# A change to a kernel

A Trainium2 kernel in raw Bass. Each change is traced through the code before it is run; then its result is given, and at the end why.

## The inputs

From the reference program:

~~~python
D_MODEL = 1024
BATCH = 1
SEQ = 512
DEPTH = 1
CHUNK = 64
N_MEM = 256
HEAD_DIM = 64
FOX_HEADS = 8
CHUNK_HEADS = 8
FOX_WIDTH = FOX_HEADS * HEAD_DIM
CHUNK_WIDTH = CHUNK_HEADS * HEAD_DIM
IN_COLS = 3 * FOX_WIDTH + FOX_HEADS + 3 * CHUNK_WIDTH
Q_BLOCK = 128
LEFT_CHUNKS = 8
REL_CLIP = 128
NUM_REL = CHUNK + REL_CLIP
MEM_HEADS = 4
MEM_HEAD_DIM = D_MODEL // MEM_HEADS
D_FF = -(-8 * D_MODEL // 768) * 256
EPS = 1e-6
NEG_INF = -1e30
N_MIXERS = 3
ATTN_GROUPS = ((128, 1), (512, 4), (2048, 16))
ATTN_N_GROUPS = len(ATTN_GROUPS)
ATTN_HEADS_PER_GROUP = 8
ATTN_HEAD_DIM = 64
ATTN_BLOCK = 128
ATTN_GROUP_WIDTH = ATTN_HEADS_PER_GROUP * ATTN_HEAD_DIM
ATTN_IN_WIDTH = ATTN_N_GROUPS * 3 * ATTN_GROUP_WIDTH
CONV_CHANNELS = D_MODEL
CONV_WIDTH = 31
HGRN_EXPAND = 128
HGRN_HEADS = D_MODEL // HGRN_EXPAND
HGRN_KEY_DIM = HGRN_HEADS * HGRN_EXPAND
HGRN_HEAD_V = D_MODEL // HGRN_HEADS
HGRN_VALUE_DIM = HGRN_HEADS * HGRN_HEAD_V
HGRN_CHUNK = 64
FFN_HIDDEN = 2816
def setup_inputs(seed=0):
    out = dict(first_inputs(seed))
    for name, value in second_inputs(seed + 1).items():
        if name != "x":
            out[name + "_2"] = value
    return out
def setup_inputs(seed=0):
    import zlib
    import numpy as np
    out = dict(_drawn_inputs(seed))
    spreads = {}
    factors = {'mixer_norm_2': 8.0,
     'ffn_norm_2': 6.859,
     'attn_q_gain_2': 8.0,
     'attn_k_gain_2': 8.0,
     'ffn_conv_b_2': 7.098}
    for name, (base, spread) in spreads.items():
        noise = np.random.default_rng([zlib.crc32(name.encode()), seed]).standard_normal(out[name].shape)
        drawn = base * np.exp(spread * noise) if base else spread * noise
        out[name] = __import__('jax').numpy.asarray(drawn.astype(out[name].dtype))
    for name, factor in factors.items():
        out[name] = (out[name] * factor).astype(out[name].dtype)
    return out
~~~

## The kernel

This version passes the check below. Parts that the changes do not touch are left out, as marked.

~~~python
import concourse.bass as bass
from concourse import mybir
from contextlib import ExitStack
S = 512
D = 1024
KT = D // 128
N_MEM = 256
HEADS = 8
HW = 512
N_REL = 192
D_FF = 2816
FT = D_FF // 128
IN_COLS = 3080
EPS = 1e-6
NEG = -1e30
# ... lines 16 to 24 stand in the diff
    ("ffn_up", 22, 2, 2, "dve"), ("ffn_down", 11, 1, 0, ""),
    ("dil_in", 18, 2, 2, "dve"), ("dil_out", 2, 4, 4, "dve"),
    ("conv_up", 22, 2, 2, "dve"), ("conv_down", 11, 1, 0, ""),
]
class Gemm:
    def __init__(self, name, chunks, signals, tiles, freed_by, chunk0, signal0, freed0):
        self.name, self.chunks, self.signals, self.tiles = name, chunks, signals, tiles
        self.freed_by, self.chunk0, self.signal0, self.freed0 = freed_by, chunk0, signal0, freed0
        self.signal_end = signal0 + chunks * signals
        self.freed_end = freed0 + chunks * tiles
def plan():
    gemms, chunk, signal, freed = {}, 0, 0, {"act": 0, "dve": 0, "": 0}
    for name, n, signals, tiles, by in GEMMS:
        gemms[name] = Gemm(name, n, signals, tiles, by, chunk, signal, freed[by])
        chunk, signal, freed[by] = chunk + n, signal + n * signals, freed[by] + n * tiles
    return gemms, chunk
class Chunk:
    def __init__(self, gemm, i, per, o):
        at = gemm.chunk0 + o
        self.gemm, self.i, self.o, self.slot_o = gemm, i, o, o % 2
        self.c, self.g = i * per + o, i * per + at
        self.slot, self.next_slot = at % 2, (at + 1) % 2
        self.next_loads = i * (per // 2 * 32) + ((at + 1) // 2 * 32 + 32)
        self.before = i * (per * gemm.signals) + (gemm.signal0 + o * gemm.signals)
        self.freed = i * (per * gemm.tiles) + (gemm.freed0 + o * gemm.tiles)
        self.first = isinstance(i, int) and self.g == 0
        self.first_of_gemm = isinstance(i, int) and self.c == 0
        self.second_of_gemm = isinstance(i, int) and self.c == 1
        self.last_of_gemm = isinstance(i, int) and self.c == gemm.chunks - 1
        self.last = self.last_of_gemm and gemm.name == GEMMS[-1][0]
def over_chunks(eng, gemm, body, peel=0, tail=0):
    odd = gemm.chunks % 2
    tail = tail or (odd and gemm.chunks > 1)
    if odd:
        body(Chunk(gemm, 0, 2, 0))
    for t in range(peel):
        for s in range(2):
            body(Chunk(gemm, t, 2, s + odd))
    turns = gemm.chunks // 2 - peel - tail
    if turns > 0:
        with eng.Fori(0, turns) as i:
            for s in range(2):
                body(Chunk(gemm, i, 2, s + odd + 2 * peel))
    for t in range(tail):
        for s in range(2):
            body(Chunk(gemm, turns + peel + t, 2, s + odd))
def pool_splits(ch):
    return ch.gemm.name == "dil_in" or (
        ch.gemm.name in ("mem_q", "ffn_up", "conv_up") and (ch.first_of_gemm or ch.second_of_gemm))
def two_blocks_kernel(nc, A, out):
    F, R = mybir.dt.float32, mybir.dt.float32r
    ALU, ACT, AX = mybir.AluOpType, mybir.ActivationFunctionType, mybir.AxisListType
    ds = bass.ds
    G, TOTAL = plan()
# ... lines 79 to 103 left out
    with ctx:
        def sb(name, shape, dt=F):
            return ctx.enter_context(nc.sbuf_tensor(name, shape, dt))
        def sem(name):
            return ctx.enter_context(nc.semaphore(name))
# ... lines 109 to 111 left out
        a_hi = sb("a_hi", [128, KT, S], R)
        a_lo = sb("a_lo", [128, KT, S], R)
        x_t = sb("x_t", [128, KT, S])
        arena = sb("arena", [128, 21504])
        work = sb("work", [128, 3072])
        masks = sb("masks", [128, 896], R)
        ident = sb("ident", [128, 128])
# ... lines 119 to 121 left out
        ones = sb("ones", [128, 128])
        mean_head = sb("mean_head", [128, 128])
        std = sb("std", [128, S])
# ... lines 125 to 127 left out
        rstd = sb("rstd", [128, S])
        mix_gain = sb("mix_gain", [128, KT])
        vec = sb("vec", [128, 3 * 128])
        gate_bias = sb("gate_bias", [8, 1])
        eps = sb("eps", [128, 1])
        x_sq = sb("x_sq", [128, 4])
        x_std = sb("x_std", [128, 4])
        x_rstd = sb("x_rstd", [128, 4])
# ... lines 136 to 152 left out
        ps = ctx.enter_context(nc.psum_tensor("ps", [128, 8, 512], F))
        rel_dram = nc.dram_tensor("rel_dram", [HEADS, 640], F, kind="Internal").ap()
        def region(start, *shape):
            n = 1
            for d in shape:
                n *= d
            ap = arena[:, start:start + n]
            if len(shape) == 2:
                ap = ap.rearrange("p (a b) -> p a b", b=shape[1])
            return ap
        def slots(start, n, width):
            return work[:, start:start + n * width].rearrange("p (a b) -> p a b", b=width)
        def flat(start, n):
            return arena[:, ds(start, n)]
        def pair_of_hidden(c):
            return flat(c * (2 * S), 2 * S).rearrange("p (a n) -> p a n", a=2)
        QK_1, V_1, REL, HEADS_1, Y_1, MEM_K, MEM_V, MEM_Q, V_2 = (
            0, 8192, 12288, 16384, 4096, 0, 2048, 8192, 12288)
        v_1 = region(8192, 8, HW)
        rel = region(12288, HEADS, S)
        rel_rows = arena[0:HEADS, 12288:12288 + 640]
        rel_back = region(16384, HEADS, S)
        rel_pad = region(0, 2, S)
        causal_made = region(20864, 128)
# ... lines 177 to 183 stand in the diff
        mem_v = region(2048, 2, D)
        mem_q_pad = region(12288, 4, S)
        hidden = region(0, FT, S)
        y_ffn = region(12288, KT, S)
        gate_act = region(16384, 2, S)
        conv = region(17408, 4, S)
        up = region(19456, 4, S)
        v_2 = region(12288, 12, HW)
# ... lines 192 to 194 left out
        decay = masks[:, 0:512]
# ... lines 196 to 203 left out
        square_sum = slots(4 * S, 1, S)[:, 0, :]
        diagonal = slots(5 * S, 1, S)[:, 0, :]
        eps_mean = square_sum
        x_squares = {"mem_pre": y_1, "ffn_pre": y_1, "mixer_2": y_ffn, "ffn_2": y_ffn}
        vec_rows = region(20480, 3, 128)
        raw_loaded = [sem("raw_loaded_0"), sem("raw_loaded_1")]
        weights_hi = sem("weights_hi")
        weights_split = sem("weights_split")
        tile_done = sem("tile_done")
# ... lines 213 to 220 stand in the diff
        out_stored = sem("out_stored")
        const_step, const_ready, mask_step, mask_ready = (
            sem("const_step"), sem("const_ready"), sem("mask_step"), sem("mask_ready"))
        vec_cleared, vec_turned, vec_ready = sem("vec_cleared"), sem("vec_turned"), sem("vec_ready")
        gate_step, decay_ready = sem("gate_step"), sem("decay_ready")
        rel_row, rel_ready, rel_padded = sem("rel_row"), sem("rel_ready"), sem("rel_padded")
        bias_open = sem("bias_open")
        scores_done, max_done, probs_done, turned, turned_read, values_done, recip_done, heads_done = (
            sem(n) for n in ("scores_done", "max_done", "probs_done", "turned", "turned_read",
                             "values_done", "recip_done", "heads_done"))
        q_padded = sem("q_padded")
        packed_hi, packed_lo = sem("packed_hi"), sem("packed_lo")
        pad_cleared, pad_1_cleared, pad_2_cleared = sem("pad_cleared"), sem("pad_1_cleared"), sem("pad_2_cleared")
        row_step, heads_scaled = sem("row_step"), sem("heads_scaled")
        silu_done, gate_scaled, up_scaled = sem("silu_done"), sem("gate_scaled"), sem("up_scaled")
        rows_free = {n: sem(f"rows_free_{n}") for n in ("ffn_up", "conv_up")}
        x_added = {n: sem(f"x_added_{n}") for n in ("mix_post", "mem_post", "ffn_post")}
        hidden_written, hidden_hi, hidden_split = sem("hidden_written"), sem("hidden_hi"), sem("hidden_split")
# ... lines 239 to 245 left out
        x_block2, x_final = sem("x_block2"), sem("x_final")
        freed_down, down_done = sem("freed_down"), [sem("down_done_1"), sem("down_done_2")]
        out_turned, out_copied = sem("out_turned"), sem("out_copied")
        class Norm:
            def __init__(self, n, more):
                self.sq, self.added, self.sum, self.std, self.inverse, self.spread = (
                    sem(f"{n}_{s}") for s in ("sq", "added", "sum", "std", "inverse", "spread"))
                self.value, self.rstd, self.hi, self.ready = (
                    sem(f"{n}_{s}") if s in more else None for s in ("value", "rstd", "hi", "ready"))
        norms = {n: Norm(n, ("value",)) for n in ("mix_post", "mem_post", "ffn_post")}
        norms.update({n: Norm(n, ("rstd", "hi", "ready")) for n in ("mem_pre", "ffn_pre", "mixer_2", "ffn_2")})
        class Turn:
            def __init__(self, turned, hi, read, before):
                self.turned, self.hi, self.read, self.before = turned, hi, read, before
        turns = {n: Turn(*(sem(f"{n}_{s}") for s in ("turned", "hi", "read")), 0) for n in ("x", "xs", "mem", "mix")}
        mix = turns["mix"]
        turns["memo"] = Turn(mix.turned, mix.hi, mix.read, KT)
        turns["dil"] = Turn(mix.turned, mix.hi, mix.read, 2 * KT)
# ... lines 264 to 269 stand in the diff
        def in_order_of(name, tile):
            return tile.rearrange("p (j r) -> p j r", r=4) if name == "mixer_2" else tile
        def vcol(name, k):
            return vec[:, ds(k + VEC[name], 1)]
        class Units:
# ... lines 275 to 289 left out
            def turned(self, u):
# ... lines 291 to 439 left out
        def _(sp):
# ... lines 441 to 459 left out
            def load_vectors():
# ... lines 461 to 472 left out
                for name, key in (("q_gain", "attn_q_gain_2"), ("k_gain", "attn_k_gain_2")):
                    for half in range(2):
                        at = VEC[name]
# ... lines 476 to 495 left out
        def _(pool):
            pool.memset(ident[:, :], 0.0).then_inc(const_step, 1)
            pool.memset(causal_made, 0.0).then_inc(const_step, 1)
            pool.memset(sel_col[:, :], 0.0).then_inc(const_step, 1)
            pool.memset(ones[:, :], 1.0).then_inc(const_ready, 1)
            for n in ("mix_post", "mem_post", "ffn_post"):
                pool.sem_inc(norms[n].added, CREDIT)
            pool.memset(decay.bitcast(F), 0.0).then_inc(const_ready, 1)
            pool.wait_ge(const_step, 3)
            pool.affine_select(out=ident[:, :], in_=ident[:, :], compare_op=ALU.not_equal, fill=1.0,
                               base=0, pattern=[[-1, 128]], channel_multiplier=1).then_inc(const_ready, 1)
            pool.affine_select(out=causal_made, in_=causal_made, compare_op=ALU.is_ge, fill=NEG,
                               base=0, pattern=[[-1, 128]], channel_multiplier=1).then_inc(const_ready, 1)
            pool.affine_select(out=sel_col[:, :], in_=sel_col[:, :], compare_op=ALU.not_equal, fill=-1.0,
                               base=0, pattern=[[-1, HEADS]], channel_multiplier=1).then_inc(const_step, 1)
            pool.wait_ge(const_step, 4)
            pool.affine_select(out=sel_col[:, :], in_=sel_col[:, :], compare_op=ALU.not_equal, fill=-1.0,
                               base=-32, pattern=[[-1, HEADS]], channel_multiplier=1).then_inc(const_ready, 1)
# ... lines 514 to 520 stand in the diff
            pool.tensor_copy(rel, rel_back[:, :, ::-1]).then_inc(rel_row, 1)
            pool.wait_ge(rel_row, 3)
            pool.memset(rel[0:64, :, S - 64:S], NEG).then_inc(rel_ready, 1)
            pool.wait_ge(rel_ready, 1)
            for b in range(2):
# ... lines 526 to 558 left out
            def split_lo(ch):
                pool.wait_ge(weights_split, ch.g + (1 + CREDIT))
                pool.wait_ge(weights_hi, ch.g + 2)
                pool.tensor_tensor(w_lo[:, ch.next_slot, :], raw[:, ch.next_slot, :],
                                   w_hi[:, ch.next_slot, :].bitcast(F), ALU.subtract).then_inc(weights_split, 1)
# ... lines 564 to 606 left out
        def _(act):
            def split_hi(ch):
                act.wait_ge(raw_loaded[ch.next_slot], ch.next_loads)
                if not ch.first:
                    act.wait_ge(tile_done, ch.before)
                act.activation(w_hi[:, ch.next_slot, :], raw[:, ch.next_slot, :], ACT.Copy).then_inc(weights_hi, 1)
            def load_root(n):
                act.activation(ahead_of_root[:, n:n + 1], eps[:, :], ACT.Sqrt)
# ... lines 615 to 636 left out
            def turned_hi(turn, tiles, gain, columns):
                for f in range(tiles):
                    act.wait_ge(turn.turned, turn.before + f + 1)
                    act.activation(columns(a_hi, f), ps[:, 4 + f % 4, :].rearrange("p (r j) -> p r j", r=4),
                                   ACT.Identity, scale=1.0 if gain is None else gain(f)).then_inc(turn.hi, 1)
# ... lines 642 to 644 left out
            def tiles_out(name, write, norm=None, split_ahead=False):
                def body(ch):
                    if not (split_ahead and ch.first_of_gemm) and not (split_ahead == 2 and ch.second_of_gemm):
                        split_hi(ch)
                    for j in range(2):
                        act.wait_ge(tile_done, ch.before + (j + 1))
                        if norm is not None:
                            tile = 2 * ch.c + j
                            act.wait_ge(norm.added, tile + (CREDIT - 3))
                            act.activation(squares[:, 2 * ch.o + j, :], ps[:, 2 * ch.o + j, :], ACT.Square)\
                               .then_inc(norm.sq, 1)
                        write(ch, j, ps[:, (ch.o * 2 + j) % 4, :]).then_inc(freed["act"], 1)
                over_chunks(act, G[name], body, peel=int(bool(split_ahead)))
            def feature_tiles(dst, first=0, tokens=S):
                return lambda ch, j, src: act.activation(
                    arena[:, ds(ch.c * (2 * tokens) + (dst + (first + j) * tokens), tokens)], src[:, 0:tokens], ACT.Copy)
            def token_tiles_out(name, write, blocks, split_ahead=False):
                def body(ch):
                    if not split_ahead or ch.o >= 2:
                        split_hi(ch)
                    if ch.o % 2:
                        for b in range(blocks):
                            if b % (blocks // 2) == 0:
                                act.wait_ge(tile_done, ch.before + (b // (blocks // 2) + 1))
                            write(ch, b, ps[:, (ch.o // 2 * blocks + b) % 4, :]).then_inc(freed["act"], 1)
                over_chunks(act, G[name], body, peel=int(bool(split_ahead)))
            def exps(units, p, u):
# ... lines 672 to 681 left out
                act.activation(units.probs(u), units.scores(u), ACT.Exp, bias=neg_max[:, u % 4:u % 4 + 1],
                               accum_out=row_sum[:, u % 4:u % 4 + 1]).then_inc(probs_done, 1)
# ... lines 684 to 690 left out
            def dilated_lead(p, u):
# ... lines 692 to 699 left out
                for a, cols in DILATED.halves(u):
                    last = act.activation(DILATED.probs(u)[:, cols], DILATED.scores(u)[:, cols], ACT.Exp,
                                          bias=stats[:, 0, a, i:i + 1], accum_out=stats[:, 1, a, i:i + 1])
# ... lines 703 to 711 left out
            def dilated_attention():
                load_exp()
                act.wait_ge(pad_2_cleared, 1)
                act.wait_ge(freed["dve"], CREDIT + G["dil_in"].freed0 + 28)
                for half in range(2):
                    DILATED.pad(act, 0, half)
                act.wait_ge(tile_done, G["dil_in"].signal_end - 2)
                for step in range(3):
                    packed[0].hi(act, 0, step)
                act.wait_ge(tile_done, G["dil_in"].signal_end)
                for step in range(3):
                    packed[1].hi(act, 0, step)
                DILATED.pipeline(act, lead=dilated_lead)
                joint_ratio(DILATED.pairs - 1, 1)
            act.sem_inc(freed["act"], CREDIT)
            act.sem_inc(probs_done, CREDIT)
            act.dma_start(mix_gain[:, :], A["g_mix_pre"][0].rearrange("(k p) -> p k", p=128),
# ... lines 729 to 778 stand in the diff
                               scale=vcol("mem_kv_pre", f)).then_inc(turns["mem"].hi, 1)
            attention(FOX)
            attention(CHUNKED)
            tiles_out("mem_k", feature_tiles(MEM_K, tokens=N_MEM))
            split_hi(Chunk(G["mem_v"], 0, 2, 0))
            act.wait_ge(heads_done, CREDIT + 64)
            for b in range(4):
                for half in range(2):
# ... lines 787 to 789 left out
                    act.activation(squares[:, n % 4, :], heads_1[:, b, half * HW:(half + 1) * HW], ACT.Square,
                                   accum_out=row_sq[:, n:n + 1]).then_inc(row_step, 1)
# ... lines 792 to 794 left out
            act.activation(row_std[:, :], row_sq[:, :], ACT.Sqrt, scale=1.0 / HW, bias=eps[:, :]).then_inc(row_step, 1)
# ... lines 796 to 921 left out
        def _(dve):
            def split_lo(ch):
                if pool_splits(ch):
                    return
                if ch.gemm.name in ("mem_q", "ffn_up", "dil_out", "conv_up"):
                    dve.wait_ge(weights_split, ch.g + (1 + CREDIT))
                dve.wait_ge(weights_hi, ch.g + 2)
                dve.tensor_tensor(w_lo[:, ch.next_slot, :], raw[:, ch.next_slot, :],
                                  w_hi[:, ch.next_slot, :].bitcast(F), ALU.subtract).then_inc(weights_split, 1)
# ... lines 931 to 991 left out
            def turned_lo(turn, tiles, gain, columns):
                for f in range(tiles):
                    dve.wait_ge(turn.hi, turn.before + f + 1)
                    src = ps[:, 4 + f % 4, :].rearrange("p (r j) -> p r j", r=4)
                    hi = columns(a_hi, f).bitcast(F)
                    if gain is None:
                        dve.tensor_tensor(columns(a_lo, f), src, hi, ALU.subtract).then_inc(turn.read, 1)
                    else:
                        dve.scalar_tensor_tensor(out=columns(a_lo, f), in0=src, scalar=gain(f), in1=hi,
                                                 op0=ALU.mult, op1=ALU.subtract).then_inc(turn.read, 1)
            def splits(name, split_ahead=False):
                done = lambda ch: (split_ahead and ch.first_of_gemm) or (split_ahead == 2 and ch.second_of_gemm)
                over_chunks(dve, G[name], lambda ch: None if done(ch) else split_lo(ch), peel=int(bool(split_ahead)))
# ... lines 1005 to 1085 left out
            def dilated_attention():
# ... lines 1087 to 1091 left out
                def whole_lo(f):
                    dve.wait_ge(turns["dil"].hi, 2 * KT + f + 1)
                    strided = lambda a: a[:, 4 + f, :].rearrange("p (j r) -> p r j", r=4)
                    dve.tensor_tensor(strided(a_lo), dil_half_1[:, f % 2, :].rearrange("p (r j) -> p r j", r=4),
                                      strided(a_hi).bitcast(F), ALU.subtract).then_inc(turns["dil"].read, 1)
# ... lines 1097 to 1102 left out
            dve.memset(eps[:, :], EPS).then_inc(const_ready, 1)
# ... lines 1104 to 1107 left out
            dve.sem_inc(weights_split, CREDIT)
            dve.sem_inc(freed["dve"], CREDIT)
            dve.sem_inc(hidden_written, CREDIT)
            dve.sem_inc(dil_rstd, CREDIT)
            dve.sem_inc(sum_ready, JOINT)
# ... lines 1113 to 1161 stand in the diff
                dve.tensor_tensor_reduce(out=slots(0, 4, S)[:, n, :], in0=mem_tok[:, n, :], in1=mem_tok[:, n, :],
                                         scale=1.0, scalar=0.0, op0=ALU.mult, op1=ALU.add,
                                         accum_out=mem_sq[:, n:n + 1]).then_inc(mem_step, 1)
            dve.wait_ge(mem_step, 4)
# ... lines 1166 to 1168 left out
            dve.reciprocal(mem_rstd[:, :], mem_std[:, :]).then_inc(mem_step, 1)
            dve.wait_ge(mem_step, 7)
            for n in range(4):
                dve.tensor_scalar(mem_tok[:, n, :], mem_tok[:, n, :], mem_rstd[:, n // 2:n // 2 + 1], None,
                                  ALU.mult).then_inc(mem_scaled, 1)
            splits("chunk_v")
            dve.wait_ge(pad_1_cleared, 1)
            dve.wait_ge(freed["act"], CREDIT + G["fox_qk"].freed_end)
            for half in range(2):
                pad(FOX, 0, half)
            for f in range(KT):
                dve.wait_ge(turns["mem"].hi, f + 1)
                dve.scalar_tensor_tensor(out=a_lo[:, f, 0:N_MEM], in0=ps[:, 4 + f % 4, 0:N_MEM],
                                         scalar=vcol("mem_kv_pre", f), in1=a_hi[:, f, 0:N_MEM].bitcast(F),
                                         op0=ALU.mult, op1=ALU.subtract).then_inc(turns["mem"].read, 1)
            dve.wait_ge(freed["act"], CREDIT + G["chunk_v"].freed_end)
# ... lines 1185 to 1191 left out
            dve.reciprocal(row_rstd[:, :], row_std[:, :]).then_inc(row_step, 1)
# ... lines 1193 to 1319 left out
            def convolved(ch):
# ... lines 1321 to 1330 left out
                for j in range(2):
                    u, src = conv[:, 2 * ch.slot_o + j, :], up[:, 2 * ch.slot_o + j, :]
# ... lines 1333 to 1352 left out
        def _(pe):
            def three(dst, stationary, moving, start, stop, across=False):
                (s_hi, s_lo), (m_hi, m_lo) = stationary, moving
                pe.matmul(dst, s_hi, m_hi, start=start, stop=False, skip_group_check=across)
                pe.matmul(dst, s_hi, m_lo, start=False, stop=False, skip_group_check=across)
                return pe.matmul(dst, s_lo, m_hi, start=False, stop=stop, skip_group_check=across)
            def weights(slot, k_tiles):
                return tuple(w[:, slot, :].rearrange("p (k n) -> p k n", k=k_tiles) for w in (w_hi, w_lo))
            def enter(name, previous):
                if previous and G[previous].freed_by:
                    pe.wait_ge(freed[G[previous].freed_by], CREDIT + G[previous].freed_end)
            def chunk_ready(ch):
                pe.wait_ge(weights_split, ch.g + 1 + CREDIT)
            def feature_chunk(ch, bank0, tokens=S, tiles=2, k_tiles=KT):
                first = KT - k_tiles
                by = ch.gemm.freed_by
                chunk_ready(ch)
# ... lines 1370 to 1375 stand in the diff
                                     (a_hi[:, first + k, 0:tokens], a_lo[:, first + k, 0:tokens]), k == 0, k == k_tiles - 1)
                        if ch.second_of_gemm and ch.gemm.name in deferred and j == 1 and k == 3:
                            spread(norms[deferred[ch.gemm.name]])
                        if ch.last_of_gemm and ch.gemm.name in post_norm and j == 1 and k == 6:
                            summed_but_last(norms[post_norm[ch.gemm.name]])
                    last.then_inc(tile_done, 1)
                    if ch.second_of_gemm and ch.gemm.name in deferred and j == 0:
                        norm = norms[deferred[ch.gemm.name]]
                        pe.wait_ge(norm.added, 1)
                        by_token(square_sum, True, True).then_inc(norm.sum, 1)
            deferred = {"mem_q": "mem_pre", "ffn_up": "ffn_pre", "conv_up": "ffn_2"}
            post_norm = {"mix_out": "mix_post", "mem_o": "mem_post"}
            def closing(ch):
                chunk_ready(ch)
                whi, wlo = weights(ch.slot, KT)
                for k in range(KT):
                    for j in range(2):
                        if k == 0:
                            pe.wait_ge(freed[ch.gemm.freed_by], ch.freed + (j + 1))
                        cols = slice(j * 128, j * 128 + 128)
                        last = three(ps[:, 2 * ch.slot_o + j, :], (whi[:, k, cols], wlo[:, k, cols]),
                                     (a_hi[:, k, :], a_lo[:, k, :]), k == 0, k == KT - 1, across=True)
                        if k == KT - 1:
                            last.then_inc(tile_done, 1)
                    if k == 1:
                        last.then_inc(rows_free[ch.gemm.name], 1)
            def opening(ch, ready, after=None, tiles=2, k_tiles=KT, before=0):
                chunk_ready(ch)
                whi, wlo = weights(ch.slot, k_tiles)
                for k in range(k_tiles):
                    pe.wait_ge(ready, before + k + 1)
                    for j in range(tiles):
                        if k == 0:
                            pe.wait_ge(freed[ch.gemm.freed_by], ch.freed + (j + 1))
                        cols = slice(j * 128, j * 128 + 128)
                        at = KT - k_tiles + k
                        last = three(ps[:, j, :], (whi[:, k, cols], wlo[:, k, cols]), (a_hi[:, at, :], a_lo[:, at, :]),
                                     k == 0, k == k_tiles - 1, across=True)
                        if k == k_tiles - 1:
# ... lines 1415 to 1431 stand in the diff
                whi, wlo = weights(ch.slot, 4)
# ... lines 1433 to 1438 stand in the diff
                        last = three(ps[:, banks[b], :], (a_hi[:, at, tok], a_lo[:, at, tok]), (whi[:, k, :], wlo[:, k, :]),
                                     at == 0, at == KT - 1, across=True)
                    if second and b % (blocks // 2) == blocks // 2 - 1:
                        last.then_inc(tile_done, 1)
                    if between and b == 0:
                        between()
                if not second:
                    last.then_inc(tile_done, 2)
            def token_major(name, previous, blocks=4, peel=0):
                enter(name, previous)
                def body(ch):
                    token_chunk(ch, blocks, [(ch.o // 2 * blocks + b) % 4 for b in range(blocks)],
                                lambda b: ch.freed + (b + 1))
                over_chunks(pe, G[name], body, peel)
            def down(name, previous, base, after=None):
                def body(ch):
                    chunk_ready(ch)
                    pe.wait_ge(hidden_split, ch.c + (base + 1))
                    whi, wlo = weights(ch.slot, 2)
                    done = down_done[int(base > 0)]
                    for j in (4, 5, 6, 7, 0, 1, 2, 3) if ch.first_of_gemm else range(8):
                        if ch.first_of_gemm and j == 0:
                            enter(name, previous)
                        for k in range(2):
                            cols = slice(j * 128, j * 128 + 128)
                            at = 2 * (ch.o % 2) + k
                            last = three(ps[:, j, :], (whi[:, k, cols], wlo[:, k, cols]),
                                         (a_hi[:, at, :], a_lo[:, at, :]), ch.first_of_gemm and k == 0,
                                         k == 1, across=True)
                        if ch.last_of_gemm:
                            last.then_inc(done, 1)
                            if after:
                                after(j)
                    if ch.last_of_gemm:
                        pe.wait_ge(done, 8)
                        pe.sem_inc(tile_done, 1)
                    else:
                        last.then_inc(tile_done, 1)
                over_chunks(pe, G[name], body)
            def by_token(of, first, last, by_residue=False):
                for b in range(4):
                    part = of.rearrange("p (j r) -> p r j", r=4)[:, b, :] if by_residue else of[:, b * 128:(b + 1) * 128]
                    at = pe.matmul(ps[:, 4, b:b + 1], part, ones[:, 0:1],
# ... lines 1482 to 1517 left out
            def turn_probs(units):
                def f(p, u):
# ... lines 1520 to 1527 left out
                    last.then_inc(turned, 1)
# ... lines 1529 to 1537 left out
                                         units.value(p, u, b), start=b == 0, stop=b == blocks - 1)
                    last.then_inc(values_done, 1)
                return f
            def attention(units):
                units.pipeline(pe, lead=lead(units), turn=turn_probs(units), values=values(units))
# ... lines 1543 to 1549 stand in the diff
                for b in range(blocks):
                    last = pe.transpose(ps[:, 4 + f % 4, b * 128:(b + 1) * 128], src(f, b), ident[:, :])
                last.then_inc(t.turned, 1)
            def turning(t, src, tiles=KT):
                for f in range(4):
                    turn_tile(t, f, src)
                def after(k):
# ... lines 1557 to 1590 stand in the diff
            attention(CHUNKED)
            pe.wait_ge(heads_done, CREDIT + 64)
            feature_major("mem_k", "chunk_v", N_MEM)
            token_major("mem_v", "", 2, 1)
            pe.wait_ge(heads_scaled, 8)
            after = turning(turns["mix"], lambda f, b: heads_1[:, b, f * 128:(f + 1) * 128])
            feature_major("mix_out", "", ready=turns["mix"].read, after=after, tail=1, closes=False)
# ... lines 1598 to 1602 left out
            after = turning(turns["memo"], lambda f, b: heads_1[:, b, f * 128:(f + 1) * 128])
# ... lines 1604 to 1618 left out
            def dilated_turn(p, u):
# ... lines 1620 to 1622 left out
                for b in range(DILATED.near(u) // 128, 4):
                    cols = slice(b * 128, b * 128 + 128)
# ... lines 1625 to 1720 left out
~~~

## The check

Each version is built for the chip and then run in the instruction-level simulator with its race detector on. The run must end, and the outputs must be finite and agree with the reference within bounds. A version can fail by a data race, a semaphore race, a deadlock, NaN or inf, wrong values, a read of memory that it has not written, or a refusal by the build. The simulator fills memory that was never written with NaN and refuses most reads of bytes that still belong to an earlier tile.

## Change 1, to the kernel above

~~~diff
--- before.py
+++ after.py
@@ -16,9 +16,9 @@
 CHUNK = 2048
 CREDIT = 4
 GEMMS = [
-    ("forget", 1, 1, 1, "act"),
-    ("fox_qk", 4, 2, 2, "act"), ("fox_v", 2, 2, 2, "act"),
-    ("chunk_qk", 4, 2, 2, "act"), ("chunk_v", 2, 2, 2, "act"),
+    ("forget", 1, 1, 1, "dve"),
+    ("fox_qk", 4, 2, 2, "dve"), ("fox_v", 2, 2, 2, "act"),
+    ("chunk_qk", 4, 2, 2, "dve"), ("chunk_v", 2, 2, 2, "act"),
     ("mem_k", 4, 2, 2, "act"), ("mem_v", 4, 2, 1, "act"),
     ("mix_out", 4, 2, 2, "act"),
     ("mem_q", 4, 2, 2, "dve"), ("mem_o", 4, 2, 2, "act"),
@@ -177,7 +177,7 @@
         heads_1 = region(16384, 4, D)
         q_pad_1 = region(20480, 2, S)
         x_tok = region(16384, 4, D)
-        x_scaled = region(0, 4, D)
+        x_in_squares = region(0, 4, D)
         mem_tok = heads_1[:, :, HW:D]
         y_1 = region(4096, KT, S)
         mem_k = region(0, KT, N_MEM)
@@ -213,8 +213,8 @@
         freed = {"act": sem("freed_by_act"), "dve": sem("freed_by_dve")}
         x_loaded = [sem(f"x_loaded_{b}") for b in range(4)]
         gain_loaded = sem("gain_loaded")
-        x_squared, x_rooted, x_inverted, x_ready = (
-            sem(n) for n in ("x_squared", "x_rooted", "x_inverted", "x_ready"))
+        x_squared, x_rooted, x_inverted, x_spread, x_rstd_out = (
+            sem(n) for n in ("x_squared", "x_rooted", "x_inverted", "x_spread", "x_rstd_out"))
         mem_loaded, vec_loaded, mem_step, mem_scaled = (
             sem(n) for n in ("mem_loaded", "vec_loaded", "mem_step", "mem_scaled"))
         rel_loaded, rel_stored, rel_spread = sem("rel_loaded"), sem("rel_stored"), sem("rel_spread")
@@ -264,6 +264,8 @@
         VEC = {"mix_pre": 0, "mix_post": 8, "mem_pre": 16, "mem_kv_pre": 24, "mem_post": 32, "ffn_pre": 40,
                "ffn_post": 48, "mixer_2": 56, "ffn_2": 64, "fox_out": 72, "chunk_out": 76, "conv_b": 80,
                "tap0": 128, "tap1": 172, "tap2": 256, "q_gain": 300, "k_gain": 303}
+        X_BANK = (4, 0, 1, 2, 5, 6, 7, 4)
+        FORGET_BANK, SPREAD_BANK = 3, 5
         def operand_tile(a, name, k):
             tile = a[:, k, :]
             return tile.rearrange("p (r j) -> p j r", r=4) if name == "mixer_2" else tile
@@ -514,7 +516,9 @@
             pool.wait_ge(rel_row, 2)
             pool.dma_start(rel_dram, rel_rows).then_inc(rel_stored, 16)
             pool.wait_ge(rel_stored, 16)
-            pool.wait_ge(turns["x"].turned, KT)
+            pool.wait_ge(turns["xs"].turned, KT)
+            pool.wait_ge(x_squared, 3)
+            pool.wait_ge(x_rooted, 1)
             pool.dma_start(rel_back, bass.AP(rel_dram.tensor, 0, [[1, 128], [640, HEADS], [1, S]]))\
                 .then_inc(rel_spread, 16)
             pool.wait_ge(rel_spread, 16)
@@ -729,50 +733,60 @@
                           allow_slow_non_contiguous=True).then_inc(gain_loaded, 16)
             act.dma_start(gate_bias[:, :], A["b_fgate"][0].rearrange("(h a) -> h a", a=1),
                           allow_slow_non_contiguous=True).then_inc(gain_loaded, 16)
-            for b in range(4):
-                act.wait_ge(x_squared, b + 1)
-                act.activation(x_std[:, b:b + 1], x_sq[:, b:b + 1], ACT.Sqrt, scale=1.0 / D, bias=eps[:, :])\
-                   .then_inc(x_rooted, 1)
-                act.wait_ge(x_inverted, b + 1)
-                act.activation(x_scaled[:, b, :], x_tok[:, b, :], ACT.Copy, scale=x_rstd[:, b:b + 1]).then_inc(x_ready, 1)
+            act.wait_ge(const_ready, 6)
+            load_root(0)
+            act.wait_ge(x_loaded[1], 16)
+            act.activation(x_in_squares[:, 1, :], x_tok[:, 1, :], ACT.Square, accum_out=x_sq[:, 1:2])
             act.wait_ge(raw_loaded[0], 32)
             act.activation(w_hi[:, 0, 0:HEADS * KT], raw[:, 0, 0:HEADS * KT], ACT.Copy).then_inc(weights_hi, 1)
             straight = lambda a, f: a[:, f, :].rearrange("p (r j) -> p r j", r=4)
+            def x_hi(f):
+                act.wait_ge(turns["xs"].turned, f + 1)
+                act.activation(a_hi[:, f, :], ps[:, X_BANK[f], :], ACT.Identity, scale=mix_gain[:, f:f + 1])\
+                   .then_inc(turns["xs"].hi, 1)
+            def x_out(f):
+                act.activation(x_t[:, f, :], ps[:, X_BANK[f], :], ACT.Copy).then_inc(turns["x"].read, 1)
             act.wait_ge(gain_loaded, 32)
-            turned_hi(turns["xs"], KT, lambda f: mix_gain[:, f:f + 1], straight)
+            x_hi(0)
+            act.wait_ge(x_squared, 3)
+            act.activation(x_std[:, :], x_sq[:, :], ACT.Sqrt, scale=1.0 / D, bias=eps[:, :]).then_inc(x_rooted, 1)
+            x_out(0)
+            for f in range(1, KT):
+                x_hi(f)
             z, e, u_, ln = (work[0:8, a * S:(a + 1) * S] for a in range(4))
             first = Chunk(G["forget"], 0, 2, 0)
             split_hi(first)
+            x_out(3), x_out(4)
             act.wait_ge(tile_done, 1)
             split_hi(Chunk(G["fox_qk"], 0, 2, 0))
-            act.wait_ge(const_ready, 6)
+            for f in (5, 6, 7):
+                x_out(f)
             act.activation(ident_r[:, :], ident[:, :], ACT.Copy).then_inc(decay_ready, 1)
             act.activation(causal, causal_made, ACT.Copy).then_inc(decay_ready, 1)
-            act.activation(z, ps[0:8, 0, :], ACT.Identity, bias=gate_bias[:, :]).then_inc(freed["act"], 1)
-            act.wait_ge(freed["act"], CREDIT + 1)
+            act.wait_ge(x_spread, 1)
+            act.activation(rstd[:, :], ps[:, SPREAD_BANK, :], ACT.Copy).then_inc(x_rstd_out, 1)
+            act.wait_ge(freed["dve"], CREDIT + 1)
+            act.activation(z, z, ACT.Identity, bias=gate_bias[:, :]).then_inc(gate_step, 1)
+            act.wait_ge(gate_step, 1)
             act.activation(e, z, ACT.Abs).then_inc(gate_step, 1)
-            act.wait_ge(gate_step, 1)
+            act.wait_ge(gate_step, 2)
             act.activation(e, e, ACT.Exp, scale=-1.0).then_inc(gate_step, 1)
-            act.wait_ge(gate_step, 3)
+            act.wait_ge(gate_step, 4)
             act.activation(ln, u_, ACT.Ln).then_inc(gate_step, 1)
-            def x_out(tiles):
-                for f in tiles:
-                    act.wait_ge(turns["x"].turned, f + 1)
-                    act.activation(x_t[:, f, :], ps[:, 4 + f % 4, :], ACT.Copy).then_inc(turns["x"].read, 1)
-            x_out(range(4))
-            tiles_out("fox_qk", feature_tiles(QK_1), split_ahead=True)
-            act.wait_ge(gate_step, 12)
+            over_chunks(act, G["fox_qk"], lambda ch: None if ch.first_of_gemm else split_hi(ch), peel=1)
+            act.wait_ge(gate_step, 13)
             act.activation(decay[0:8, :], decay_made, ACT.Copy).then_inc(decay_ready, 1)
-            x_out(range(4, KT))
             act.wait_ge(vec_turned, 1)
             gains = slice(VEC["q_gain"], VEC["k_gain"])
             for cols, scale in ((slice(0, gains.start), 1.0), (slice(gains.stop, 384), 1.0), (gains, 0.125)):
                 act.activation(vec[:, cols], ps[:, 4, cols], ACT.Copy, scale=scale).then_inc(vec_ready, 1)
-            token_tiles_out("fox_v", lambda ch, b, src: act.activation(v_1[:, b, :], src, ACT.Copy), 4)
-            tiles_out("chunk_qk", feature_tiles(QK_1, 8))
+            token_tiles_out("fox_v", lambda ch, b, src: act.activation(v_1[:, b, :], src, ACT.Copy,
+                                                                       scale=x_rstd[:, b:b + 1]), 4)
+            over_chunks(act, G["chunk_qk"], split_hi)
             act.wait_ge(mem_step, 5)
             act.activation(mem_std[:, :], mem_sq[:, 0:2], ACT.Sqrt, scale=1.0 / D, bias=eps[:, :]).then_inc(mem_step, 1)
-            token_tiles_out("chunk_v", lambda ch, b, src: act.activation(v_1[:, 4 + b, :], src, ACT.Copy), 4)
+            token_tiles_out("chunk_v", lambda ch, b, src: act.activation(v_1[:, 4 + b, :], src, ACT.Copy,
+                                                                         scale=x_rstd[:, b:b + 1]), 4)
             for f in range(KT):
                 act.wait_ge(turns["mem"].turned, f + 1)
                 act.activation(a_hi[:, f, 0:N_MEM], ps[:, 4 + f % 4, 0:N_MEM], ACT.Identity,
@@ -1113,49 +1127,74 @@
             dve.sem_inc(joint_out, JOINT)
             for s in (max_done, turned_read, recip_done, heads_done):
                 dve.sem_inc(s, CREDIT)
-            for b in range(4):
+            for b in (0, 2, 3):
                 dve.wait_ge(x_loaded[b], 16)
-                dve.tensor_tensor_reduce(out=work[:, (b % 2) * D:(b % 2 + 1) * D], in0=x_tok[:, b, :], in1=x_tok[:, b, :],
+                dve.tensor_tensor_reduce(out=x_in_squares[:, b, :], in0=x_tok[:, b, :], in1=x_tok[:, b, :],
                                          scale=1.0, scalar=0.0, op0=ALU.mult, op1=ALU.add,
                                          accum_out=x_sq[:, b:b + 1]).then_inc(x_squared, 1)
-                dve.wait_ge(x_rooted, b + 1)
-                dve.reciprocal(x_rstd[:, b:b + 1], x_std[:, b:b + 1]).then_inc(x_inverted, 1)
             dve.wait_ge(weights_hi, 1)
             dve.tensor_tensor(w_lo[:, 0, 0:HEADS * KT], raw[:, 0, 0:HEADS * KT], w_hi[:, 0, 0:HEADS * KT].bitcast(F),
                               ALU.subtract).then_inc(weights_split, 1)
             straight = lambda a, f: a[:, f, :].rearrange("p (r j) -> p r j", r=4)
+            def x_lo(f):
+                dve.wait_ge(turns["xs"].hi, f + 1)
+                dve.scalar_tensor_tensor(out=a_lo[:, f, :], in0=ps[:, X_BANK[f], :], scalar=mix_gain[:, f:f + 1],
+                                         in1=a_hi[:, f, :].bitcast(F), op0=ALU.mult, op1=ALU.subtract)\
+                   .then_inc(turns["xs"].read, 1)
             dve.wait_ge(gain_loaded, 32)
-            turned_lo(turns["xs"], KT, lambda f: mix_gain[:, f:f + 1], straight)
+            for f in range(KT):
+                x_lo(f)
+            for f in (1, 2):
+                dve.tensor_copy(x_t[:, f, :], ps[:, X_BANK[f], :]).then_inc(turns["x"].hi, 1)
             split_lo(Chunk(G["forget"], 0, 2, 0))
+            dve.wait_ge(x_rooted, 1)
+            dve.reciprocal(x_rstd[:, :], x_std[:, :]).then_inc(x_inverted, 1)
+            dve.wait_ge(x_inverted, 1)
+            dve.tensor_tensor(diagonal.rearrange("p (b n) -> p b n", b=4),
+                              ident[:, :].rearrange("p (b n) -> p b n", b=1).to_broadcast([128, 4, 128]),
+                              x_rstd[:, :].rearrange("p (b n) -> p b n", n=1).to_broadcast([128, 4, 128]),
+                              ALU.mult).then_inc(x_inverted, 1)
             split_lo(Chunk(G["fox_qk"], 0, 2, 0))
             z, e, u_, ln = (work[0:8, a * S:(a + 1) * S] for a in range(4))
-            r, w = std[0:8, :], rstd[0:8, :]
-            dve.wait_ge(gate_step, 2)
+            r, w = std[0:8, :], square_sum[0:8, :]
+            dve.wait_ge(tile_done, 1)
+            dve.wait_ge(x_rstd_out, 1)
+            dve.tensor_tensor(z, ps[0:8, FORGET_BANK, :], rstd[0:8, :], ALU.mult).then_inc(freed["dve"], 1)
+            dve.wait_ge(gate_step, 3)
             dve.tensor_scalar(u_, e, 1.0, None, ALU.add).then_inc(gate_step, 1)
-            dve.wait_ge(gate_step, 4)
+            dve.wait_ge(gate_step, 5)
             dve.tensor_scalar(r, u_, -1.0, None, ALU.add).then_inc(gate_step, 1)
-            dve.wait_ge(gate_step, 5)
+            dve.wait_ge(gate_step, 6)
             dve.tensor_tensor(r, e, r, ALU.subtract).then_inc(gate_step, 1)
             dve.reciprocal(w, u_).then_inc(gate_step, 1)
-            dve.wait_ge(gate_step, 7)
+            dve.wait_ge(gate_step, 8)
             dve.tensor_tensor(r, r, w, ALU.mult).then_inc(gate_step, 1)
-            dve.wait_ge(gate_step, 8)
+            dve.wait_ge(gate_step, 9)
             dve.tensor_tensor(r, r, ln, ALU.add).then_inc(gate_step, 1)
-            dve.wait_ge(gate_step, 9)
+            dve.wait_ge(gate_step, 10)
             dve.scalar_tensor_tensor(out=r, in0=z, scalar=0.0, in1=r, op0=ALU.min, op1=ALU.subtract)\
                .then_inc(gate_step, 1)
             dve.memset(w, 1.0).then_inc(gate_step, 1)
-            dve.wait_ge(gate_step, 11)
+            dve.wait_ge(gate_step, 12)
             dve.tensor_tensor_scan(decay_made, w, r, 0.0, ALU.mult, ALU.add).then_inc(gate_step, 1)
             dve.wait_ge(rel_loaded, 16)
             dve.tensor_copy(rel_rows[:, 0:64], rel_rows[:, 64:65].to_broadcast([HEADS, 64])).then_inc(rel_row, 1)
             dve.tensor_copy(rel_rows[:, 256:640], rel_rows[:, 255:256].to_broadcast([HEADS, 384])).then_inc(rel_row, 1)
-            splits("fox_qk", split_ahead=True)
+            def query_keys(name, first, split_ahead=False):
+                def body(ch):
+                    if not (split_ahead and ch.first_of_gemm):
+                        split_lo(ch)
+                    for j in range(2):
+                        dve.wait_ge(tile_done, ch.before + (j + 1))
+                        dve.tensor_tensor(flat(ch.c * (2 * S) + (QK_1 + (first + j) * S), S), ps[:, (ch.o * 2 + j) % 4, :],
+                                          rstd[:, :], ALU.mult).then_inc(freed["dve"], 1)
+                over_chunks(dve, G[name], body, peel=int(split_ahead))
+            query_keys("fox_qk", 0, split_ahead=True)
             dve.wait_ge(decay_ready, 3)
             dve.tensor_tensor(decay[32:40, :], decay_made, decay[0:8, :].bitcast(F), ALU.subtract)\
                .then_inc(decay_ready, 1)
             splits("fox_v")
-            splits("chunk_qk")
+            query_keys("chunk_qk", 8)
             dve.wait_ge(vec_ready, 3)
             dve.wait_ge(mem_loaded, 32)
             for n in range(4):
@@ -1370,6 +1409,8 @@
                 whi, wlo = weights(ch.slot, k_tiles)
                 for j in range(tiles):
                     pe.wait_ge(freed[by], ch.freed + (j + 1))
+                    if ch.gemm.name == "chunk_qk":
+                        bank_left("fox_v", ch, j, 2)
                     cols = slice(j * 128, j * 128 + 128)
                     for k in range(k_tiles):
                         last = three(ps[:, (bank0 + j) % 4, 0:tokens], (whi[:, k, cols], wlo[:, k, cols]),
@@ -1415,17 +1456,44 @@
                             last.then_inc(tile_done, 1)
                     if after:
                         after(k)
+            def bank_left(name, ch, tile, tiles):
+                at = ch.o * tiles + tile
+                if isinstance(ch.i, int) and ch.i == 0 and at < 4:
+                    pe.wait_ge(freed[G[name].freed_by], CREDIT + G[name].freed_end - 3 + at)
+            def fox_opening(ch):
+                whi, wlo = weights(ch.slot, KT)
+                pe.wait_ge(weights_hi, ch.g + 1)
+                for j in range(2):
+                    pe.wait_ge(freed["dve"], ch.freed + (j + 1))
+                    pe.wait_ge(turns["x"].hi, j + 1)
+                    cols = slice(j * 128, j * 128 + 128)
+                    for k in range(KT):
+                        pe.matmul(ps[:, j, :], whi[:, k, cols], a_hi[:, k, :], start=k == 0, stop=False)
+                        pe.matmul(ps[:, j, :], whi[:, k, cols], a_lo[:, k, :], start=False, stop=False)
+                    if j == 0:
+                        chunk_ready(ch)
+                    for k in range(KT):
+                        last = pe.matmul(ps[:, j, :], wlo[:, k, cols], a_hi[:, k, :], start=False, stop=k == KT - 1)
+                    last.then_inc(tile_done, 1)
+                    if j == 0:
+                        pe.wait_ge(x_inverted, 2)
+                        pe.wait_ge(turns["x"].read, 3)
+                        pe.matmul(ps[:, SPREAD_BANK, :], ones[:, :], diagonal, start=True, stop=True).then_inc(x_spread, 1)
             def feature_major(name, previous, tokens=S, tiles=2, k_tiles=KT, ready=None, after=None, tail=0,
-                              closes=True, before=0):
+                              closes=True, before=0, peel=0):
                 enter(name, previous)
                 def body(ch):
                     if ch.first_of_gemm and ready is not None:
                         opening(ch, ready, after, tiles, k_tiles, before)
+                    elif ch.first_of_gemm and name == "fox_qk":
+                        fox_opening(ch)
                     elif ch.last_of_gemm and tail and closes:
                         closing(ch)
                     else:
+                        if ch.second_of_gemm and name == "fox_qk":
+                            pe.wait_ge(turns["x"].read, 2)
                         feature_chunk(ch, ch.o * tiles, tokens, tiles, k_tiles)
-                over_chunks(pe, G[name], body, int(ready is not None), tail)
+                over_chunks(pe, G[name], body, peel or int(ready is not None), tail)
             def token_chunk(ch, blocks, banks, freed_tiles, between=None):
                 second = ch.o % 2
                 chunk_ready(ch)
@@ -1433,6 +1501,8 @@
                 for b in range(blocks):
                     if not second:
                         pe.wait_ge(freed[ch.gemm.freed_by], freed_tiles(b))
+                        if ch.gemm.name in ("fox_v", "chunk_v"):
+                            bank_left({"fox_v": "fox_qk", "chunk_v": "chunk_qk"}[ch.gemm.name], ch, b, 1)
                     tok = slice(b * 128, b * 128 + 128)
                     for k in range(4):
                         at = 4 * second + k
@@ -1543,7 +1613,6 @@
             for s in (scores_done, turned, values_done, dil_mean):
                 pe.sem_inc(s, CREDIT)
             pe.wait_ge(const_ready, 6)
-            pe.wait_ge(x_ready, 4)
             def turn_tile(t, f, src, blocks=4):
                 if f >= 4:
                     pe.wait_ge(t.read, t.before + f - 3)
@@ -1557,34 +1626,46 @@
                     if k + 4 < tiles:
                         turn_tile(t, k + 4, src)
                 return after
-            after = turning(turns["xs"], lambda f, b: x_scaled[:, b, f * 128:(f + 1) * 128])
+            def unused(n):
+                for _ in range(n):
+                    pe.matmul(ps[:, FORGET_BANK, :], decay[:, 0:128], decay, start=True, stop=True, skip_group_check=True)
+            def x_turned(f, b):
+                return pe.transpose(ps[:, X_BANK[f], b * 128:(b + 1) * 128], x_tok[:, b, f * 128:(f + 1) * 128], ident[:, :])
+            unused(6)
+            for b in range(4):
+                pe.wait_ge(x_loaded[b], 16)
+                for f in range(KT - 1):
+                    last = x_turned(f, b)
+                    if b == 3:
+                        last.then_inc(turns["xs"].turned, 1)
+                unused(3)
             first = Chunk(G["forget"], 0, 2, 0)
             chunk_ready(first)
             whi, wlo = (w[:, 0, 0:HEADS * KT].rearrange("p (k n) -> p k n", k=KT) for w in (w_hi, w_lo))
             for k in range(KT):
                 pe.wait_ge(turns["xs"].read, k + 1)
-                last = three(ps[0:HEADS, 0, :], (whi[:, k, :], wlo[:, k, :]), (a_hi[:, k, :], a_lo[:, k, :]),
+                last = three(ps[0:HEADS, FORGET_BANK, :], (whi[:, k, :], wlo[:, k, :]), (a_hi[:, k, :], a_lo[:, k, :]),
                              k == 0, k == KT - 1, across=True)
                 if k == KT - 1:
                     last.then_inc(tile_done, 1)
-                after(k)
-            x_src = lambda f, b: x_tok[:, b, f * 128:(f + 1) * 128]
-            for f in range(4):
-                turn_tile(turns["x"], f, x_src)
-            feature_major("fox_qk", "forget")
-            for f in range(4, KT):
-                turn_tile(turns["x"], f, x_src)
+                if k == 1:
+                    pe.wait_ge(turns["x"].read, 1)
+                    for b in range(4):
+                        last = x_turned(KT - 1, b)
+                    last.then_inc(turns["xs"].turned, 1)
+            feature_major("fox_qk", "", peel=1)
             pe.wait_ge(vec_loaded, 18 * 16)
-            pe.wait_ge(turns["x"].read, 5)
+            pe.wait_ge(turns["x"].read, 6)
             for t in range(3):
                 last = pe.transpose(ps[:, 4, t * 128:(t + 1) * 128], vec_rows[:, t, :], ident[:, :])
             last.then_inc(vec_turned, 1)
-            token_major("fox_v", "")
-            feature_major("chunk_qk", "")
-            token_major("chunk_v", "")
+            token_major("fox_v", "", peel=1)
+            feature_major("chunk_qk", "", peel=1)
+            token_major("chunk_v", "", peel=1)
             pe.wait_ge(mem_scaled, 4)
             turn(turns["mem"], KT, lambda f, b: mem_tok[:, 2 * b + f // 4, f % 4 * 128:(f % 4 + 1) * 128], 2)
             enter("", "chunk_v")
+            enter("", "chunk_qk")
             pe.wait_ge(decay_ready, 4)
             pe.wait_ge(turns["mem"].read, 6)
             attention(FOX)
~~~

### Trace

1. The hunks, in order.
 - GEMMS: "forget", "fox_qk" and "chunk_qk" move from `freed["act"]` to `freed["dve"]`, so `plan()` gives new `freed0`/`freed_end` values on both counters.
 - Regions: `x_scaled` becomes `x_in_squares` (arena 0..4095).
 - Semaphores: `x_ready` goes; `x_spread` and `x_rstd_out` come.
 - `X_BANK`, `FORGET_BANK` 3 and `SPREAD_BANK` 5 are new.
 - Pool: the waits before the DMA into `rel_back` change (it lies over `x_tok`).
 - ACT: one Square, one Sqrt, `x_hi`, `x_out`, the copy of `rstd`, the bias on `z`, and V scaled by `x_rstd`; it no longer evacuates the query/key tiles.
 - DVE: three square sums, `x_lo`, `diagonal`, the product into `z`, gate counts up by one, and `query_keys`.
 - PE: `bank_left`, `fox_opening`, `unused`, transposes straight from `x_tok`, forget in bank 3, peels.

2. New counters. On dve: forget has freed0 0 and end 1; fox_qk 1 to 9; chunk_qk 9 to 17. On act: fox_v 0 to 4; chunk_v 4 to 8; mem_k 8 to 16. Each sem starts with CREDIT = 4.

3. Banks of the transposes. Tile 7 reuses bank 4 of tile 0. PE at k == 1 has passed `turns["xs"].read` 2 and waits `turns["x"].read` 1, which is `x_out(0)`. All three readers of tile 0 are therefore done. Tiles 1 and 2 sit in banks 0 and 1; `fox_opening` waits `turns["x"].hi` j + 1, their copies on DVE. Tile 3 in bank 2 is covered by `turns["x"].read` 2 before the second chunk. Bank 5 held tile 4; the spread waits `read` 3, which is tile 4 in the order 0, 3, 4. These close.

4. Does the start deadlock through the spread? PE's spread needs `x_inverted` 2. DVE reaches it after `x_lo` 0..7 and `split_lo(forget)`, which needs `weights_hi` 2 from ACT's `split_hi(first)`, placed before `x_out(3), x_out(4)`. `fox_opening` j = 0 has `chunk_ready` at g = 1, `weights_split` 6 = CREDIT + 2, met by the two splits already made. ACT then waits `x_spread`, copies `rstd`, and DVE's `z` product waits `tile_done` 1 and `x_rstd_out` 1. No cycle there.

5. Gate counts: z 1, Abs 2, Exp 3, u_ 4, Ln 5, r 6, r and w 7 and 8, then 9, 10, 11, memset 12, scan 13. The waits 1, 2, 3, 4, 5, 6, 8, 9, 10, 12, 13 agree. `w` moved to `square_sum`, so `rstd` survives for `query_keys`.

6. Bank hand-over between counters. fox_qk's second chunk waits `freed["dve"]` 4 and 5; 5 is the forget tile, read from bank 3. fox_v waits, through `bank_left`, dve 4 + 9 - 3 + at = 10..13, the last four fox_qk tiles. chunk_qk waits act 4 + 4 - 3 + at = 5..8, and chunk_v waits dve 18..21. Banks are handed over in order, and `enter("", "chunk_qk")` was added before the FOX attention.

7. The warm-up `unused(6)` reads `decay`, which Pool memset to 0.0 with a `const_ready` increment; PE waits `const_ready` 6. It writes bank 3 ahead of the forget product on the same queue, whose first matmul has `start` at k == 0. This closes.

8. Pool's DMA over `x_tok`: PE's reads end with `turns["xs"].turned` 8, DVE's with `x_squared` 3, and ACT's Square precedes the Sqrt that raises `x_rooted`. On the Trainium skill's account ACT is a strict FIFO, so the overwrite comes after the Square.

9. Same-engine read: ACT's Square writes `x_sq[:, 1:2]` through `accum_out` with no increment, and the Sqrt reads `x_sq[:, :]` after `x_squared` 3, which only DVE raises. Is the write landed? The VectorE page of the Trainium skill tells of a ScalarE accumulator read stale by the next operation, and of one intervening DVE op removing the DVE hazard. Here a weight copy and `x_hi(0)` lie between, along with several waits, none of which implies the Square's completion. Values are likely right; whether the detector objects stays open. This is a possible race, not a certain one.

10. Which unmoved lines still name the moved counters? DVE, after `splits("chunk_v")`, keeps `dve.wait_ge(freed["act"], CREDIT + G["fox_qk"].freed_end)`. The name `G["fox_qk"].freed_end` is now the dve total, 9, so the line waits for `freed["act"]` 13. Before the change that was forget 1 + fox_qk 8 on act, plus CREDIT, and was met.

11. What can `freed["act"]` reach by then? CREDIT 4, four from fox_v's blocks (`token_tiles_out` increments on its odd chunk, 4 blocks), and four from chunk_v: 12. The former increment on `z` is removed, and the query/key tiles increment dve. The next printed increment on act is mem_k's first tile, `tiles_out("mem_k", ...)`, after `attention(FOX)` and `attention(CHUNKED)`.

12. Can ACT get to mem_k while DVE is held at 13? Before the attentions ACT runs the loop on `turns["mem"].turned`, f = 0..7. PE's `turn` for f >= 4 waits `t.read` f - 3, and `turns["mem"].read` is raised by the DVE loop that stands after the blocked wait and its `pad(FOX, 0, half)`. So PE stops at f = 4, ACT stops at `turned` 5, and DVE stays at 12 of 13. Each waits for the next for ever.

13. Does DVE reach that line at all? `query_keys("chunk_qk", 8)` needs tile_done from PE; `mem_step` 5 is raised by DVE and answered by ACT's `mem_std` after its chunk_qk splits; `splits("chunk_v")` needs `weights_hi` from ACT. None depends on the blocked wait. The other old wait, `CREDIT + G["chunk_v"].freed_end` = 12, would pass.

14. Weighing: the held wait at 13 against a reachable 12 is certain on every schedule and follows from printed lines. The unsemaphored `x_sq` accumulator in step 9 comes earlier in time but is only possible. The forecast is a deadlock at DVE's FOX padding, with the race as the alternative.

Verdict before the run: it deadlocks (chance of passing: 3 in 100).

### Result

The version failed with a data race.

~~~text
RaceCondition: Single-core race (core 0)
READ(x_sq) without proper synchronization with prior op WRITE(x_sq) which is Activation instruction #4, but this READ is only synchronized with Activation instructions through #0.
Prior Instruction I-1197 : ACT Activation wait:S[x_loaded_1]>=16 out=[dt.float32@arena_set+1024:[[21504, 128], [1, 1024]], dt.float32@x_sq_set+1:[[4, 128], [1, 1]]] in=[dt.float32@arena_set+17408:[[21504, 128], [1, 1024]], 0, 1, 0] func=ActivationFunctionType.Square 
Current Instruction I-1204 : ACT Activation wait:S[x_squared]>=3 out=[dt.float32@x_std_set:[[4, 128], [1, 4]]] in=[dt.float32@x_sq_set:[[4, 128], [1, 4]], dt.float32@eps_set:[[1, 128], [1, 1]], 0.0009765625, 0] func=ActivationFunctionType.Sqrt  update:S[x_rooted]++1
~~~

## Trying a fix

Step 9 found it: I-1197 writes `x_sq[:, 1:2]` without an increment, and I-1204 waits only `x_squared` 3, all DVE's. Count the Square, wait 4. Steps 10 to 12's held wait moves to `freed["dve"]` at `chunk_qk`'s end, 21, covering DVE's own query/key writes.

~~~diff
--- before.py
+++ after.py
@@ -518,5 +518,5 @@
             pool.wait_ge(rel_stored, 16)
             pool.wait_ge(turns["xs"].turned, KT)
-            pool.wait_ge(x_squared, 3)
+            pool.wait_ge(x_squared, 4)
             pool.wait_ge(x_rooted, 1)
             pool.dma_start(rel_back, bass.AP(rel_dram.tensor, 0, [[1, 128], [640, HEADS], [1, S]]))\
@@ -737,5 +737,5 @@
             load_root(0)
             act.wait_ge(x_loaded[1], 16)
-            act.activation(x_in_squares[:, 1, :], x_tok[:, 1, :], ACT.Square, accum_out=x_sq[:, 1:2])
+            act.activation(x_in_squares[:, 1, :], x_tok[:, 1, :], ACT.Square, accum_out=x_sq[:, 1:2]).then_inc(x_squared, 1)
             act.wait_ge(raw_loaded[0], 32)
             act.activation(w_hi[:, 0, 0:HEADS * KT], raw[:, 0, 0:HEADS * KT], ACT.Copy).then_inc(weights_hi, 1)
@@ -749,5 +749,5 @@
             act.wait_ge(gain_loaded, 32)
             x_hi(0)
-            act.wait_ge(x_squared, 3)
+            act.wait_ge(x_squared, 4)
             act.activation(x_std[:, :], x_sq[:, :], ACT.Sqrt, scale=1.0 / D, bias=eps[:, :]).then_inc(x_rooted, 1)
             x_out(0)
@@ -1213,5 +1213,5 @@
             splits("chunk_v")
             dve.wait_ge(pad_1_cleared, 1)
-            dve.wait_ge(freed["act"], CREDIT + G["fox_qk"].freed_end)
+            dve.wait_ge(freed["dve"], CREDIT + G["chunk_qk"].freed_end)
             for half in range(2):
                 pad(FOX, 0, half)
~~~

Three DVE sums and one Square make exactly 4, so both waits count every increment and the Sqrt follows all four writes. DVE issues all 17 tile increments before its wait for 21, so that wait can be met. The remaining risk is a later hidden fault: a left-out line that still relies on ACT's order for the query/key tiles, or another unsignalled access in the new start. Chance of passing: 72 in 100.

The patched version failed with a data race.

~~~text
PsumBankConflict: PSUM bank conflict (core 0): DVE READ(ps) and the earlier Activation READ(ps) both use PSUM bank 4, partitions 0-31, and nothing orders them: the earlier instruction is Activation instruction #8 and engine DVE is only synchronized with Activation instructions through #6. Two engines may not access one 2048-byte PSUM bank within the same 32-partition quadrant at the same time, reads included and whether or not their bytes overlap (here partitions 0-127 on Activation and 0-127 on DVE): the bank is one single-ported RAM per partition and the hardware does not arbitrate. On trn2 the NEFF runs to completion and NRT reports TRAINIUM_NC_ERROR_TYPE_PSUM_COLLISION (NRT_EXEC_COMPLETED_WITH_ERR, code 1004), a colliding read can return corrupted data and a colliding Activation or DVE write is mostly dropped; measured for every pairing of a PE write, an Activation read or write and a DVE read or write in one block, clean across quadrants and across banks. Order the two with a semaphore wait, or put them on different banks. (neuron-cc's scheduler fences such pairs, in a pass conc
~~~

### A second try, on top of the first

The first fault is gone and another that it hid now shows; the message is cut after "in a pass conc". Counting from the Square as Activation #4: the weight copy is #5, `x_hi(0)` #6, the Sqrt #7 and `x_out(0)` #8. DVE's `x_lo(0)` waits `turns["xs"].hi` 1, so it knows ACT through #6, while `x_out(0)` also reads bank 4. Step 3 counts readers against PE only. The same slip stands at `x_out(3), x_out(4)`, unordered with `x_lo(3)` and `x_lo(4)` in banks 2 and 5. Tiles 5 to 7 are safe behind `tile_done` 1, since the forget product waits `turns["xs"].read` 8. A repair orders each pair: DVE waits `turns["x"].read` 1 before its loop, and ACT waits `turns["xs"].read` 5 before tiles 3 and 4.

~~~diff
--- before.py
+++ after.py
@@ -757,4 +757,5 @@
             first = Chunk(G["forget"], 0, 2, 0)
             split_hi(first)
+            act.wait_ge(turns["xs"].read, 5)
             x_out(3), x_out(4)
             act.wait_ge(tile_done, 1)
@@ -1143,4 +1144,5 @@
                    .then_inc(turns["xs"].read, 1)
             dve.wait_ge(gain_loaded, 32)
+            dve.wait_ge(turns["x"].read, 1)
             for f in range(KT):
                 x_lo(f)
~~~

`x_out(0)` needs only DVE's square sums, which precede the new DVE wait, and `x_lo(4)` needs only `x_hi(4)`, which precedes the new ACT wait; no cycle arises. Increments beyond 1 and 5 come later on the same engines. Tiles 1 and 2 already run ACT before DVE, and the query/key and V tiles are parted by PE's waits. A left-out reader of a moved count remains the main risk. Chance of passing: 77 in 100.

The patched version passed the check.

The run confirms that both races are gone and the counts can be met; it was not a chip run. The patch cures the faults. No run tested the moved DVE wait alone, and none reported the pairs in banks 2 and 5. "`x_out(0)` needs only DVE's square sums" is false: it also follows `turns["xs"].turned` 1, ACT's Square and the loads, none of which needs `x_lo`. `x_lo(4)` likewise needs more than `x_hi(4)`: it also follows `x_out(0)` and the earlier `x_lo` calls, none of which waits for `x_out(3)`. Given up: `x_lo(0)` ahead of the Sqrt (`x_lo(1)` needs `x_hi(1)`, which stands after `x_out(0)` on ACT), and `x_out(3)` one tile earlier, as bank 2 needs only `read` 4.

## Why change 1 failed

The deciding rule is in the first message: program order on one engine does not order a read after a write. The VectorE page agrees that a same-engine read-after-write needs a semaphore. Before the change all four sums came from DVE, and each Sqrt waited `x_squared` b + 1, so each column it read had raised its count.

Whether a chip reads stale data there is unclear. The measured ScalarE case is an accumulator output read as the very next operation's `scale`. Here a weight copy and `x_hi(0)` stand between, so that measurement is not of this case.

The second rule comes from the PSUM page: ScalarE and VectorE may not access one bank and quadrant together, even when both only read. Before the change `x_t` was filled from a transpose of its own, which ACT alone read. The `turns["xs"]` tiles had one ACT reader, and DVE waited for it through `hi`. Sharing one transpose added a second ACT reader beyond that wait.

The trace in hindsight. Step 9 found the exact pair and then left it as "a possible race, not a certain one". It assumed that intervening instructions might satisfy the detector, though its own facts left no ordering edge on any schedule. Step 14 therefore ranked it below the deadlock, although the Sqrt runs long before the FOX padding.

The deadlock of steps 10 to 13 holds by the counts, but no run showed it: the races came first. The patched version waits for `freed["dve"]` 21 there, so it does not have it.

No run reported step 8's pair: `x_rooted` rises when the Sqrt, which stands after the Square in ACT's queue, completes. The patched version has Pool count the Square as well.

Step 3 is right that all three readers of tile 0 are done before PE writes bank 4 again, but it stopped there: it never asked whether two of them overlap. The second run showed that they could.

To carry over. When a change moves one of several partial results to another engine, check that a wait of the reader still covers its write; here that meant raising the semaphore the reader counts and waiting for one more. A reader on that same engine needs this too. When a PSUM bank and quadrant gains another access, a read included, order it against every other engine's accesses there, not only against the next write.
